# A change to a kernel

A Trainium2 kernel in raw Bass. Each change is traced through the code before it is run; then its result is given, and at the end why.

## The inputs

From the reference program:

~~~python
D_MODEL = 1024
BATCH = 1
SEQ = 256
DEPTH = 2
MLA_HEADS = 6
MLA_NOPE = 64
MLA_ROPE = 32
MLA_V = 64
MLA_Q_RANK = 256
MLA_KV_RANK = 128
ATTN_Q_BLOCK = 128
RET_HEADS = 5
RET_DK = 64
RET_DV = 64
RET_CHUNK = 128
MOBA_HEADS = 5
MOBA_DH = 64
MOBA_BLOCK = 256
MOBA_TOPK = 3
MOBA_Q_CHUNK = 64
ROPE_THETA = 10000.0
LN_EPS = 1e-5
RMS_EPS = 1e-6
D_FF = 2816
N_EXPERTS = 8
TOP_K = 2
D_FF_EXPERT = 3584
DN_ALPHA = (2 * DEPTH) ** 0.25
DN_BETA = (8 * DEPTH) ** -0.25
W_MLA_OUT = MLA_HEADS * MLA_V
W_RET_OUT = RET_HEADS * RET_DV
W_MOBA_OUT = MOBA_HEADS * MOBA_DH
MIX_WIDTH = W_MLA_OUT + W_RET_OUT + W_MOBA_OUT
IN_SIZES = (MLA_Q_RANK, MLA_KV_RANK, MLA_ROPE,
            RET_HEADS * RET_DK, RET_HEADS * RET_DK, RET_HEADS * RET_DV, RET_HEADS * RET_DV,
            MOBA_HEADS * MOBA_DH, MOBA_HEADS * MOBA_DH, MOBA_HEADS * MOBA_DH)
D_IN = sum(IN_SIZES)
N_DENSE = (DEPTH + 1) // 2
N_MOE = DEPTH // 2
DEPTH_2 = 1
N_MEM = 256
D_MIX = D_MODEL
D_SGU = D_MIX // 2
def setup_inputs(seed=0):
    out = dict(first_inputs(seed))
    for name, value in second_inputs(seed + 1).items():
        if name != "x":
            out[name + "_2"] = value
    return out
def setup_inputs(seed=0):
    import zlib
    import numpy as np
    out = dict(_drawn_inputs(seed))
    spreads = {}
    factors = {'q_norm_g': 8.0,
     'kv_norm_g': 4.52,
     'beta_mla': 5.297,
     'beta_moba': 7.538,
     'ffn1_norm_2': 6.266,
     'mix_norm_2': 3.067,
     'sgu_ln_g_2': 8.0,
     'sgu_ln_b_2': 8.0,
     'out_norm_a_2': 5.529,
     'out_norm_b_2': 5.196,
     'cross_norm_2': 8.0,
     'mem_norm_2': 8.0,
     'ffn2_norm_2': 8.0,
     'final_norm_2': 2.755}
    for name, (base, spread) in spreads.items():
        noise = np.random.default_rng([zlib.crc32(name.encode()), seed]).standard_normal(out[name].shape)
        drawn = base * np.exp(spread * noise) if base else spread * noise
        out[name] = __import__('jax').numpy.asarray(drawn.astype(out[name].dtype))
    for name, factor in factors.items():
        out[name] = (out[name] * factor).astype(out[name].dtype)
    return out
~~~

## The kernel

This version passes the check below. Parts that the changes do not touch are left out, as marked.

~~~python
from contextlib import ExitStack
from math import lcm
import numpy as np
import concourse.bass as bass
from concourse import mybir
ALU = mybir.AluOpType
ACT = mybir.ActivationFunctionType
F32 = mybir.dt.float32
F32R = mybir.dt.float32r
I32 = mybir.dt.int32
AX = mybir.AxisListType.X
P = 128
T = 2
S = T * P
D = 1024
# ... lines 16 to 18 left out
SPLIT = 3
LEAD = SPLIT - 1
FU = 256
UNROLL = lcm(RAW, SPLIT, 3) // 3
LB = 3 * UNROLL
# ... lines 24 to 29 left out
RET_H = MOBA_H = 5
# ... lines 31 to 35 left out
C_ROPE, C_PAIR, W_PAIR, C_RG = 384, 416, 384, 2336
O_RET, O_MOBA = 384, 704
D_FF, D_FFE, NE = 2816, 3584, 8
ROUTER = 2 * KD * NE
# ... lines 40 to 64 stand in the diff
PAIR_OF = {head: (p, s) for p, pair in enumerate(PAIRS) for s, head in enumerate(pair)}
WORK = (list(PAIRS[0]) + [("mla", n) for n in range(MLA_H)] + list(PAIRS[1]) + list(PAIRS[2]) + list(PAIRS[3])
        + list(PAIRS[4]))
# ... lines 68 to 119 left out
for _l in range(DEPTH):
# ... lines 121 to 123 left out
    STREAM += [("f0", ffn_widths(U_FF))] if _l == 0 else [("router", [ROUTER + 1024]), ("wk", [CW] * 3),
                                                         ("f1", ffn_widths(U_MOE))]
STREAM += [("f2", ffn_widths(U_FF)), ("in2", [KD // 2 * _w for _w in IN2_WIDTHS for _ in range(2)]),
           ("wv", PROJ * 2), ("out2", PROJ * 2), ("wq", PROJ * 2), ("xo", PROJ * 2), ("f3", ffn_widths(U_FF))]
AT, WIDTH = {}, []
for _name, _ws in STREAM:
# ... lines 130 to 137 stand in the diff
        if n == FOUR_HIGH.start:
            last[SPLIT] = n - SPLIT - 1
        home = min(range(SPLIT + (n in FOUR_HIGH)), key=lambda k: last[k])
        homes.append((home, n - last[home]))
# ... lines 142 to 147 stand in the diff
def _by_layer(*parts, skip=()):
# ... lines 149 to 189 left out
class Chunk:
    def __init__(self, base, it=0):
        self.raw = base % RAW
        self.split = base % SPLIT
        self.high, self.high_back = HIGH[base]
        self.width = WIDTH[base]
        self.base = base
        self.n = base + LB * it
        self.landed = 16 * (base // RAW + 1) + (16 * (LB // RAW)) * it
# ... lines 199 to 205 left out
def program(nc, stream, x_in, mem_in, pos_in, consts, route_in, cols_in, rows_in, ws_in, blank_in, out):
    with ExitStack() as ctx:
# ... lines 208 to 210 left out
        def sem(name):
            if name not in sems:
                sems[name] = ctx.enter_context(nc.semaphore(name))
            return sems[name]
# ... lines 215 to 218 left out
        def unit_sem(stage, kind):
            return sem(f"f1_{kind}" if stage == "f1" else kind)
# ... lines 221 to 268 left out
        small = sb("small", [P, 8, 16])
        lg = sb("lg", [P, 8, T, NE])
# ... lines 271 to 273 left out
        order = sb("order", [P, NE], I32)
# ... lines 275 to 279 left out
        sum_rows = nc.dram_tensor("sum_rows", ((NE - 1) * P, D), F32, kind="Internal").ap()
# ... lines 281 to 302 left out
        gexp = qkt[:, 0, 0:T * U_MOE].rearrange("p (n t) -> p n t", t=T)
# ... lines 304 to 322 left out
        def pair_columns(p, part, slot=0, heads=2):
            a = C_PAIR + W_PAIR * p + 2 * HD * part + HD * slot
# ... lines 325 to 327 left out
        hi_done = sem("hi_done")
# ... lines 329 to 339 stand in the diff
            return ap.bitcast(F32)
# ... lines 341 to 343 left out
        def _(sp):
            def load(c, row=None):
                if not (isinstance(c.n, int) and c.n < RAW):
                    sp.wait_ge(lo_done, c.n - RAW + 1)
                src = stream[c.n if row is None else row, :, 0:c.width]
# ... lines 349 to 387 stand in the diff
            sp.dma_start(ident, consts[:, CONST_AT["ident"][0]:CONST_AT["ident"][1]]).then_inc(sem("ident_in"), 16)
            sp.dma_start(bc[:, 1, :], rows_in[1, :].partition_broadcast(P)).then_inc(sem("rows1"), 16)
            n = 0
            while n < NCHUNK:
                if n == AT["f1"]:
# ... lines 393 to 403 left out
            for t in range(T):
                sp.wait_ge(sem("final"), t + 1)
                sp.dma_start(out[t * P:(t + 1) * P, :], r[:, t, :]).then_inc(sem("stored"), 16)
            sp.wait_ge(sem("stored"), 16 * T)
        @block.gpsimd
        def _(pool):
# ... lines 410 to 412 left out
            def rows(n, count, free, value):
                pool.wait_ge(*at(free[0], free[1], value))
# ... lines 415 to 461 left out
            def exchange_rows():
                def offset(n, t, c):
                    return bass.IndirectOffsetOnAxis(ap=rowi[:, n, t, c:c + 1], axis=0)
                def load(e):
                    if e > 1:
# ... lines 467 to 495 stand in the diff
                        pool.indirect_dma_start(yrow[:, t, c, :], None, sum_rows, offset(1, t, c)).then_inc(
# ... lines 497 to 511 left out
            def gating_norm():
# ... lines 513 to 524 left out
                pool.tensor_tensor(flat, flat, gate_b.unsqueeze(1).to_broadcast([P, T, 512]), ALU.add).then_inc(
# ... lines 526 to 533 left out
        def _(pe):
# ... lines 535 to 655 left out
            def ffn(name, units, ready=None, after=None):
# ... lines 657 to 677 left out
                def gate_up(a, b, ready=None):
                    for j, c in enumerate((a, b)):
                        chunk(c)
                        wh = high(c)[:, :].rearrange("p (k n) -> p k n", k=4)
                        wl = wlo[:, c.split, :].rearrange("p (k n) -> p k n", k=4)
                        for t in range(T):
                            for k in range(4):
                                kk = 4 * j + k
                                if ready and t == 0:
                                    split_done(ready, kk)
                                m = mm3(ps[t][:, :], xth[:, kk, t * P:(t + 1) * P], xtl[:, kk, t * P:(t + 1) * P],
                                        wh[:, k, :], wl[:, k, :], start=(kk == 0), stop=(kk == 7))
                        m.then_inc(used, 1)
                def down(c, u, first, last, tiles=range(T)):
# ... lines 692 to 697 left out
                    for t in tiles:
                        if last:
                            pe.wait_ge(*at(name, "ht", u + 1 + t))
                        for n in range(2):
# ... lines 702 to 705 left out
                            if last and n == 0 and name != "f1":
                                m.then_inc(sem(f"{('first', 'last')[t]}_half_{name}"), 1)
# ... lines 708 to 717 left out
                def unit(u, base, it, first):
# ... lines 719 to 763 left out
            def experts():
# ... lines 765 to 771 left out
                def turn_rows(e, g):
                    if g == 0:
                        pe.wait_ge(sem("xs_in"), 16 * e)
                    pe.wait_ge(sem("e_gx"), 2 * e + g)
# ... lines 776 to 797 left out
                def gate_up(e, bank, a, b, turned=None, behind=TURNED_BEHIND, first=False):
                    xh, xl, mine, mine_low = lane(e)
                    for j, c in enumerate((a, b)):
                        chunk(c)
                        if first:
                            pe.wait_ge(sem("e_gx"), j + 1)
                        wh = high(c)[:, :].rearrange("p (k n) -> p k n", k=4)
                        wl = wlo[:, c.split, :].rearrange("p (k n) -> p k n", k=4)
                        for k in range(4):
                            kk = 4 * j + k
                            m = mm3(ps[bank][:, :], xh[:, kk, mine], xl[:, kk, mine_low],
                                    wh[:, k, :], wl[:, k, :], start=(kk == 0), stop=(kk == 7))
                            if kk == behind and turned is not None:
                                turn(turned)
                        m.then_inc(used, 1)
                def down_few(c, u, q, first, last):
# ... lines 814 to 825 left out
                def down(c, u, q, first, last, final=False, halves=range(2)):
                    if 0 in halves:
                        chunk(c)
                        pe.wait_ge(sem("e_ht"), u + 1)
                    wh = high(c)[:, :].rearrange("p (k n) -> p k n", k=2)
                    wl = wlo[:, c.split, :].rearrange("p (k n) -> p k n", k=2)
                    cut = slice(P, 2 * P) if final else slice(0, P)
                    for n in halves:
                        for k in range(2):
                            m = mm3(ps[2 + 4 * q + n][:, :], hth[:, k, cut], htl[:, k, cut], wh[:, k, n * 512:(n + 1) * 512],
                                    wl[:, k, n * 512:(n + 1) * 512], start=first and k == 0, stop=last and k == 1)
                        if final and n == 0:
                            m.then_inc(sem("e_first_half"), 1)
                    if 1 in halves:
                        m.then_inc(used, 1)
                def turn(u):
                    pe.wait_ge(sem("e_h"), u + 1)
                    for k in range(2):
                        m = pe.transpose(ps[1][:, k * P:(k + 1) * P], hs[:, 0, k * P:(k + 1) * P], ident)
# ... lines 845 to 851 stand in the diff
                def scatter_last(t):
                    for n in range(2):
                        if t == 0:
# ... lines 855 to 863 stand in the diff
                    if j == 0:
                        pe.wait_ge(sem("e_gx"), 2 * (e + 1))
                    if s == GATES_TURN_AT:
                        turn_gates()
# ... lines 868 to 891 stand in the diff
                pe.wait_ge(*at("wk", "ev", 2))
                pe.wait_ge(sem("fold_eye"), 1)
# ... lines 894 to 909 stand in the diff
            def in2_part(g, j, t):
# ... lines 911 to 929 left out
            def dilated_step(i):
# ... lines 931 to 956 left out
                def outputs(n):
                    pt = probt[:, n % 2, :]
                    pe.wait_ge(*at("dil", "pt", n + 1))
                    if n >= 2:
                        pe.wait_ge(*at("dil", "o", n - 1))
                    col = C_PAIR2 + W_PAIR2 * (n // 2) + 2 * P + HD * (n % 2)
                    v = [h[:, t, col:col + HD] for t in range(T)]
                    o = ps[B_O + n % 2]
                    pe.matmul(o[:, 0:HD], pt[:, 0:P], v[0], start=True, stop=True)
                    pe.matmul(o[:, HD:2 * HD], pt[:, P:2 * P], v[0], start=True, stop=False)
                    pe.matmul(o[:, HD:2 * HD], pt[:, 2 * P:3 * P], v[1], start=False, stop=True).then_inc(sem("od"), 1)
# ... lines 968 to 1031 left out
            def mixer(l, xt_stage):
# ... lines 1033 to 1138 left out
                def outputs(i):
                    kind, n = WORK[i]
                    pt = probt[:, i % 2, :]
                    pe.wait_ge(*at(hd, "pt", i + 1))
                    if i >= 2:
                        pe.wait_ge(*at(hd, "o", i - 1))
                    if kind == "mla":
                        v = [vc[:, t, n, :] for t in range(T)]
                    else:
                        p, s = PAIR_OF[WORK[i]]
                        v = [h[:, t, pair_columns(p, 2, s, 1)] for t in range(T)]
                    o = ps[B_O + i % 2]
                    pe.matmul(o[:, 0:HD], pt[:, 0:P], v[0], start=True, stop=True)
                    pe.matmul(o[:, HD:2 * HD], pt[:, P:2 * P], v[0], start=True, stop=False)
                    pe.matmul(o[:, HD:2 * HD], pt[:, 2 * P:3 * P], v[1], start=False, stop=True).then_inc(sem("od"), 1)
# ... lines 1154 to 1225 left out
                first = AT[f"o{l}"] + 2
# ... lines 1227 to 1391 left out
        def _(act):
# ... lines 1393 to 1398 left out
            def hi(c):
                act.wait_ge(landed[c.raw], c.landed)
                if not (isinstance(c.n, int) and c.n < SPLIT):
                    act.wait_ge(used, c.n - c.high_back + 1)
                act.activation(high(c)[:, 0:c.width], raw[:, c.raw, 0:c.width], ACT.Copy).then_inc(hi_done, 1)
# ... lines 1404 to 1415 left out
            def split_x(stage, gain=None, kn=KD, dst=xth, banks=(0, 1, 2, 3), free=None, parts=None):
                if stage in SPREAD:
                    for k in range(KD):
# ... lines 1419 to 1421 left out
                        if free:
                            act.wait_ge(*free(k))
# ... lines 1424 to 1489 left out
            def ffn(name, units, scaled=None, aside=None, after=None):
                first_chunk = AT[name]
                def unit(u, base, it, chunks, banks=(0, 1), last=False, split=0):
# ... lines 1493 to 1496 left out
                    act.wait_ge(used, base + LB * it + 2)
# ... lines 1498 to 1528 left out
                cursor[0] = first_chunk + 3 * units - 1 + LEAD
            def experts():
                first_chunk = AT["f1"]
                def gathered(e, g):
                    act.wait_ge(sem("e_ga"), 2 * e + g + 1)
                    xh, _, mine, _ = lane(e)
# ... lines 1535 to 1564 stand in the diff
                        for t in range(T):
                            act.activation(x[:, t, :], x[:, t, :], ACT.Copy, scale=float(ALPHA)).then_inc(sem("x_scaled"), 1)
                    if s == GATES_TURN_AT:
                        act.wait_ge(sem("rt_turned"), 1)
                        act.activation(spread, ps[4][:, 0:S], ACT.Copy).then_inc(sem("rt_spread"), 1)
                    if s in GATHERS:
# ... lines 1571 to 1595 stand in the diff
                    gathered(0, g)
# ... lines 1597 to 1615 stand in the diff
            def softmax(stage, n, count):
# ... lines 1617 to 1629 left out
            def take_pair(stage, i, buf):
                act.activation(qkt[:, buf, 0:S], ps[B_TQ][:, 0:S], ACT.Copy)
                for slot in range(2):
                    rows = slice(HD * slot, HD * slot + HD)
                    if i > 0:
                        act.wait_ge(*at(stage, "s", i - 1 + slot))
# ... lines 1636 to 1649 left out
            def mixer(l):
# ... lines 1651 to 1666 left out
                def step(i):
# ... lines 1668 to 1686 left out
                    if i == MLA_SQUARES_AT:
                        act.wait_ge(*at(hd, "o", WORK.index(("mla", MLA_H - 1)) + 1))
# ... lines 1689 to 1743 left out
            for l in range(DEPTH):
# ... lines 1745 to 1747 left out
                if l == 1:
                    advance(AT["wk"] + 2)
                    act.wait_ge(sem("rt_max"), 1)
                    for t in range(T):
                        act.activation(lg[:, 1, t, :], lg[:, 0, t, :], ACT.Exp, bias=small[:, 0, t:t + 1]).then_inc(
# ... lines 1753 to 1766 left out
                        act.sem_inc(sem("e_oa"), NE + 1)
# ... lines 1768 to 1851 left out
        def _(dve):
# ... lines 1853 to 1858 left out
            def lo(c):
                dve.wait_ge(hi_done, c.n + 1)
                if c.high_back > SPLIT:
                    dve.wait_ge(used, c.n - SPLIT + 1)
                if c.base == AT["router"]:
                    dve.tensor_tensor(high(c)[:, KD * NE:ROUTER], raw[:, c.raw, 0:KD * NE],
                                      f32(high(c)[:, 0:KD * NE]), ALU.subtract)
                    dve.tensor_tensor(wlo[:, c.split, ROUTER:c.width], raw[:, c.raw, ROUTER:c.width],
                                      f32(high(c)[:, ROUTER:c.width]), ALU.subtract).then_inc(lo_done, 1)
                    return
                dve.tensor_tensor(wlo[:, c.split, 0:c.width], raw[:, c.raw, 0:c.width], f32(high(c)[:, 0:c.width]),
                                  ALU.subtract).then_inc(lo_done, 1)
# ... lines 1871 to 1998 left out
            def ffn(name, units, gated=False, scaled=None, aside=None, after=None):
                first_chunk = AT[name]
                def unit(u, base, it, chunks, banks=(0, 1), last=False, split=0):
# ... lines 2002 to 2053 left out
            def half_stats(t, n):
                dve.wait_ge(*at("f1", "resid", 2 * t + n + 1))
# ... lines 2056 to 2082 left out
            def experts():
                first_chunk = AT["f1"]
                def gathered(e, g):
                    dve.wait_ge(sem("e_gh"), 2 * e + g + 1)
                    xh, xl, mine, mine_low = lane(e)
                    turned = ps[4 + g if e == 0 else 4][:, :].rearrange("p (k s) -> p k s", k=4)
# ... lines 2089 to 2100 stand in the diff
                    dve.tensor_copy(r[:, q, 512:D], ps[3 + 4 * q][:, :]).then_inc(sem("e_od"), 1)
# ... lines 2102 to 2112 left out
                def add_second(t, n):
                    dve.wait_ge(sem("y_mixed"), 2 * t + n + 1)
# ... lines 2115 to 2129 stand in the diff
                    dve.tensor_tensor(hs[:, 0, :], sg[:, 0, :], ps[GU_BANKS[s % 2]][:, FU:2 * FU], ALU.mult).then_inc(sem("e_h"), 1)
                    if s in GATHERS:
                        gathered(*GATHERS[s])
                    if s == GATED_AT:
                        for t in range(T):
                            m = dve.tensor_scalar(gated[:, t], slots, lg[:, 6, t, NE - 1:NE], lg[:, 5, t, NE - 1:NE],
                                                  ALU.is_equal, ALU.mult)
                        m.then_inc(sem("rt_gated"), 1)
                    if s in SHARES_AT:
                        share_of_choice(SHARES_AT.index(s))
                    if s == ROWS_BACK_AT:
                        rows_back()
                    if final:
# ... lines 2143 to 2149 stand in the diff
                    if few:
                        dve.tensor_tensor(hth[:, 0:2, SLOTS_FEW:P], turned[:, :, 0:SLOTS_FEW],
# ... lines 2152 to 2154 left out
                            sem("e_ht"), 1)
                    if final:
# ... lines 2157 to 2163 stand in the diff
                            add_first(n // 2, n % 2)
                        if T <= n < 2 * T:
# ... lines 2166 to 2173 left out
                dve.sem_inc(sem("e_od"), 1)
# ... lines 2175 to 2178 left out
                gates_of_choices()
# ... lines 2180 to 2195 stand in the diff
                first_of_last_norm(scattered)
            def places_of_choices():
                dve.wait_ge(sem("rt_rank"), 1)
                link(dve.scalar_tensor_tensor(out=lg[:, 6], in0=ps[1][:, 32:48].rearrange("p (t e) -> p t e", t=T), scalar=1.0,
                                              in1=lg[:, 3], op0=ALU.add, op1=ALU.mult))
                link(dve.tensor_scalar(lg[:, 6], lg[:, 6], -1.0, None, ALU.add))
            def order_of_experts():
# ... lines 2203 to 2216 left out
                dve.tensor_copy(order[:, :], counts[:, 2]).then_inc(sem("rt_order"), 1)
# ... lines 2218 to 2251 left out
            def rows_back():
# ... lines 2253 to 2256 left out
                dve.tensor_copy(rowi[:, 1], lg[:, 7, :, 0:2]).then_inc(sem("rt_back"), 1)
# ... lines 2258 to 2277 left out
            def normed(stage, n, bank, col, count):
                dve.wait_ge(*at(stage, "od", n + 1))
                dve.wait_ge(*at(stage, "ri", count))
                dve.tensor_tensor(r[:, :, col:col + HD], ps[bank][:, 0:2 * HD].rearrange("p (t d) -> p t d", t=T),
                                  rinv[:, n, :].unsqueeze(2).to_broadcast([P, T, HD]), ALU.mult).then_inc(sem("o"), 1)
            def rotate_dilated(p):
# ... lines 2284 to 2290 left out
                dve.sem_inc(sem("rotated"), 1)
# ... lines 2292 to 2305 left out
            def mixer(l):
# ... lines 2307 to 2389 left out
                def step(i):
# ... lines 2391 to 2407 left out
                    if i == SUMS_AT:
                        dve.wait_ge(*at(hd, "o", WORK.index(("ret", RET_H - 1)) + 1))
# ... lines 2410 to 2443 left out
                dve.sem_inc(sem(f"kv{l}"), 1)
# ... lines 2445 to 2463 left out
            for slot in range(2):
                dve.memset(lone_keys[slot][HD * (1 - slot):HD * (2 - slot)], 0.0).then_inc(sem("blank_keys"), 1)
# ... lines 2466 to 2471 left out
            for l in range(DEPTH):
# ... lines 2473 to 2482 left out
                if l == 1:
# ... lines 2484 to 2486 left out
                    dve.tensor_reduce(small[:, 0, 0:T], lg[:, 0], AX, ALU.max, negate=True).then_inc(sem("rt_max"), 1)
# ... lines 2488 to 2494 left out
                    dve.scalar_tensor_tensor(out=flag[:, :], in0=small[:, 4, 1:2], scalar=NE - 1 - len(FEW) + 0.5,
                                             in1=small[:, 4, 2:3], op0=ALU.is_gt, op1=ALU.max).then_inc(sem("rt_flag"), 1)
# ... lines 2497 to 2502 left out
                    with dve.Else():
                        dve.sem_inc(sem("e_od"), NE + 1)
# ... lines 2505 to 2510 left out
                        for c in range(2):
# ... lines 2512 to 2525 stand in the diff
                        advance(AT["f2"] + LEAD - 1)
                        dve.wait_ge(used, AT["f1"] + 3 * U_MOE)
                        first_of_last_norm(dense_sum)
                    assert chained[0] == chained_by_experts
# ... lines 2530 to 2543 left out
            def angles_and_gating():
# ... lines 2545 to 2561 left out
                dve.tensor_tensor(ws, ws, const("tril").unsqueeze(1).to_broadcast([P, 8, P]), ALU.mult).then_inc(
# ... lines 2563 to 2706 left out
def lay_out_stream(a):
# ... lines 2708 to 2721 left out
    def ffn(name, gate, up, down):
        units = gate.shape[0] * gate.shape[2] // FU
        per = units // gate.shape[0]
        first_chunk = AT[name]
        for u in range(units):
# ... lines 2727 to 2729 left out
            first = first_chunk + max(3 * u - 1, 0)
            big[first] = v[:, 0:4].reshape(P, CW)
            big[first + 1] = v[:, 4:8].reshape(P, CW)
            last = first_chunk + (3 * u + 4 if u < units - 1 else 3 * u + 2)
            big[last] = down[e, c:c + FU].reshape(2, P, D).transpose(1, 0, 2).reshape(P, CW)
    first = np.cumsum([0, 256, 128, 32] + [320] * 7)
# ... lines 2736 to 2738 left out
    order = [np.arange(C_PAIR)]
    for pair in PAIRS:
        order += [head_columns(f"{kind} {part}", n) for part in "qkv" for kind, n in pair]
    order = np.concatenate(order + [head_columns("gate", n) for n in range(RET_H)])
# ... lines 2743 to 2778 left out
    order = [np.arange(2 * half_row)]
# ... lines 2780 to 2827 left out
~~~

## The check

Each version is built for the chip and then run in the instruction-level simulator with its race detector on. The run must end, and the outputs must be finite and agree with the reference within bounds. A version can fail by a data race, a semaphore race, a deadlock, NaN or inf, wrong values, a read of memory that it has not written, or a refusal by the build. The simulator fills memory that was never written with NaN and refuses most reads of bytes that still belong to an earlier tile. The race detector takes semaphore waits and drains, with what follows from them, as order. Queue order serves between TensorE's matmuls and transposes, except in the row-tile case below; on another engine it does not order a compute instruction's write after an earlier compute instruction's read, whatever the distance. It also counts as data races, when nothing orders them, two engines on one PSUM bank and 32-partition quadrant, reads included; two matmuls from different row tiles of one tiling mode into one bank and quadrant; and two Pool instructions in which different Q7 cores both read or both write the same 16 partitions, the cores being counted from each operand's start partition. A wait on an engine's compute instruction covers its earlier compute instructions. Most reads of SBUF or PSUM bytes last written under another tensor's name are refused, padding included.

## Change 1, to the kernel above

~~~diff
--- before.py
+++ after.py
@@ -40,25 +40,30 @@
 U_FF = D_FF // FU
 U_E = D_FFE // FU
 U_MOE = NE * U_E
-FEW = (2, 4, 6)
+FEW = (1, 3, 5)
 SLOTS_FEW = P // 2
-RANK_AT = (0, 1, 5, 2, 6, 3, 7, 4)
+RANK_AT = (0, 5, 1, 6, 2, 7, 3, 4)
 MIXED_AT = 8
 GU_BANKS, TURNED_BEHIND, FEW_TURNED_BEHIND = (0, 5), 1, 2
-def slot_of(e, j):
-    if e == 0 or e == NE - 1:
-        return U_E * e + j
-    return U_E * (2 * ((e - 1) // 2) + 1) + 2 * j + (e - 1) % 2
-SLOT = sorted(((e, j) for e in range(NE) for j in range(U_E)), key=lambda u: slot_of(*u))
+ALONE, COURSE = 4, (True, False, True, False, True, False, False)
+def order_of_units():
+    many = ((e, j) for e in range(NE) if e not in FEW for j in range(U_E))
+    few = ((e, j) for e in FEW for j in range(U_E))
+    units = [next(many) for _ in range(ALONE)]
+    for _ in range(U_E):
+        units += [next(few if small else many) for small in COURSE]
+    return units + list(many)
+SLOT = order_of_units()
+SLOT_OF = {unit: s for s, unit in enumerate(SLOT)}
+SAME_KIND = {e: [f for f in range(NE) if (f in FEW) == (e in FEW)] for e in range(NE)}
+ENDED = sorted(range(NE), key=lambda e: SLOT_OF[e, U_E - 1])
 FEW_BEFORE = [sum(_e in FEW for _e, _ in SLOT[:_s]) for _s in range(U_MOE)]
-GATED_AT, GATES_TURN_AT, X_SCALED_AT = slot_of(0, 6), slot_of(0, 8), slot_of(1, 7)
-SHARES_AT, ROWS_BACK_AT = (slot_of(1, 6), slot_of(1, 8)), slot_of(1, 9)
-GATHERS = {slot_of(0, 6): (1, 0), slot_of(0, 9): (1, 1), slot_of(0, 11): (2, 0), slot_of(0, 13): (2, 1)}
-for _e in range(3, NE):
-    _beside, _j = (_e - 1) // 2 * 2 - 1, 5 if _e % 2 else 9
-    for _g in range(2):
-        GATHERS[slot_of(_beside, _j + _g)] = (_e, _g)
-LOOPED = {slot_of(0, 2): 2, slot_of(NE - 1, 2): 2}
+GATED_AT, GATES_TURN_AT, X_SCALED_AT = 6, 8, 28
+SHARES_AT, ROWS_BACK_AT = (26, 30), 32
+GATHERS = {2: (1, 0), 3: (1, 1)}
+for _e in range(2, NE):
+    for _g, _ahead in enumerate((6, 4) if _e == 6 else (9, 7)):
+        GATHERS[SLOT_OF[_e, 0] - _ahead] = (_e, _g)
 NEG = -1e30
 PAIRS = ((("ret", 0), ("ret", 1)), (("ret", 2), ("ret", 3)), (("ret", 4), ("moba", 0)),
          (("moba", 1), ("moba", 2)), (("moba", 3), ("moba", 4)))
@@ -130,8 +135,8 @@
     AT[_name] = len(WIDTH)
     WIDTH += _ws
 NCHUNK = len(WIDTH)
-PAIRED = range(slot_of(1, 0), slot_of(NE - 1, 0))
-FOUR_HIGH = range(AT["f1"] + 3 * PAIRED.start + 2, AT["f1"] + 3 * PAIRED.stop - 1)
+FOUR_AT = range(ALONE + 2, ALONE + len(COURSE) * U_E)
+FOUR_HIGH = range(AT["f1"] + 3 * FOUR_AT.start + 2, AT["f1"] + 3 * FOUR_AT.stop - 1)
 def high_homes():
     last, homes = [-SPLIT, 1 - SPLIT, 2 - SPLIT, None], []
     for n in range(NCHUNK):
@@ -142,6 +147,7 @@
         last[home] = n
     return homes
 HIGH = high_homes()
+assert all(HIGH[n][0] == n % SPLIT for n in range(NCHUNK) if n not in FOUR_HIGH)
 DIL_CHUNKS = [AT["in2"] + 8 + n for n in range(7)] + [AT["wv"] + 2] + [AT["wv"] + 3] * 2 + [AT["out2"]]
 STREAM_LENGTH = [(_name, len(_ws)) for _name, _ws in STREAM]
 LAYERS = range(DEPTH)
@@ -329,11 +335,14 @@
         lo_done = sem("lo_done")
         used = sem("used")
         def lane(e):
+            a = SAME_KIND[e].index(e) % 2 * P
             if e in FEW:
-                a = (e // 2 - 1) % 2 * P
                 return mem_hi, mem_hi, slice(a, a + SLOTS_FEW), slice(a + SLOTS_FEW, a + P)
-            a = (e + 1) // 2 % 2 * P
             return xth, xtl, slice(a, a + P), slice(a, a + P)
+        def side(e):
+            return 0 if e in FEW else 1
+        def taken(e):
+            return ENDED.index(e) + 2
         def rows_of(e):
             return SLOTS_FEW if e in FEW else P
         def f32(ap):
@@ -349,39 +358,22 @@
                 sp.dma_start(raw[:, c.raw, 0:c.width], src).then_inc(landed[c.raw], 16)
             def load_experts():
                 first = AT["f1"]
-                last_down = 3 * U_E - 1
-                def base_of(e):
-                    return sp.value_load(order[0:1, e:e + 1], min_val=first, max_val=first + 3 * U_E * (NE - 1))
-                def load_slot(s, gate_up, down, it=0):
+                base_of = {0: first}
+                def load_slot(s):
                     base = first - 1 + 3 * s
-                    load(Chunk(base, it), gate_up)
-                    load(Chunk(base + 1, it), gate_up + 1)
-                    load(Chunk(base + 2, it), down)
+                    (e, j), (done, n) = SLOT[s], SLOT[s - 1]
+                    if s == ALONE:
+                        sp.wait_ge(sem("rt_order"), 1)
+                    if j == 0:
+                        base_of[e] = sp.value_load(order[0:1, e:e + 1], min_val=first, max_val=first + 3 * U_E * (NE - 1))
+                    load(Chunk(base), base_of[e] + 3 * j)
+                    load(Chunk(base + 1), base_of[e] + 3 * j + 1)
+                    load(Chunk(base + 2), base_of[done] + 3 * n + 2)
                 load(Chunk(first), first)
                 load(Chunk(first + 1), first + 1)
-                load_slot(1, first + 3, first + 2)
-                with sp.Fori(0, U_E // 2 - 1) as it:
-                    for j in (2, 3):
-                        load_slot(j, it * LB + first + 3 * j, it * LB + first + 3 * j - 1, it)
-                sp.wait_ge(sem("rt_order"), 1)
-                last = first
-                for e in range(1, NE - 1, 2):
-                    s = slot_of(e, 0)
-                    a, b = base_of(e), base_of(e + 1)
-                    load_slot(s, a, last + last_down)
-                    load_slot(s + 1, b, a + 2)
-                    with sp.Fori(0, U_E - 1) as it:
-                        load_slot(s + 2, a + it * 3 + 3, b + it * 3 + 2, it)
-                        load_slot(s + 3, b + it * 3 + 3, a + it * 3 + 5, it)
-                    last = b
-                s = slot_of(NE - 1, 0)
-                a = base_of(NE - 1)
-                load_slot(s, a, last + last_down)
-                load_slot(s + 1, a + 3, a + 2)
-                with sp.Fori(0, U_E // 2 - 1) as it:
-                    for j in (2, 3):
-                        load_slot(s + j, a + it * LB + 3 * j, a + it * LB + 3 * j - 1, it)
-                load(Chunk(first + 3 * U_MOE - 1), a + last_down)
+                for s in range(1, U_MOE):
+                    load_slot(s)
+                load(Chunk(first + 3 * U_MOE - 1), base_of[NE - 1] + 3 * U_E - 1)
             for t in range(T):
                 sp.dma_start(r[:, t, :], x_in[t * P:(t + 1) * P, :]).then_inc(sem(f"x_in{t}"), 16)
             sp.dma_start(bc[:, 0, :], rows_in[0, :].partition_broadcast(P)).then_inc(sem("rows0"), 16)
@@ -467,29 +459,30 @@
                         pool.wait_ge(sem("e_ga"), 2 * e)
                     pool.dma_start(xs, slot_rows[e * P:(e + 1) * P, :]).then_inc(sem("xs_in"), 16)
                 def store(e):
-                    pool.wait_ge(sem("e_oa"), e + 2)
-                    pool.wait_ge(sem("e_od"), e + 2)
-                    pool.dma_start(sum_rows[e * P:(e + 1) * P, :], r[:, e % 2, :]).then_inc(sem("y_out"), 16)
-                    pool.wait_ge(sem("y_out"), 16 * (e + 1))
-                    pool.sem_inc(sem("y_kept"), 1)
-                pool.sem_inc(sem("y_kept"), 2)
+                    pool.wait_ge(sem("e_oa"), taken(e))
+                    pool.wait_ge(sem("e_od"), taken(e))
+                    pool.dma_start(sum_rows[e * P:(e + 1) * P, :], r[:, side(e), :]).then_inc(sem("y_out"), 16)
+                    pool.wait_ge(sem("y_out"), 16 * (ENDED.index(e) + 1))
+                    pool.sem_inc(sem(f"y_kept{side(e)}"), 1)
                 pool.wait_ge(sem("blank"), 16 * (NE - 1))
                 pool.wait_ge(sem("rt_rows"), 1)
                 for t in range(T):
                     for c in range(2):
                         pool.indirect_dma_start(slot_rows, offset(0, t, c), x[:, t, :], None).then_inc(sem("xg_in"), 16)
                 pool.wait_ge(sem("xg_in"), 16 * 2 * T)
-                for e in range(1, 4):
-                    load(e)
+                load(1)
+                load(2)
+                load(3)
                 store(0)
-                for e in range(4, NE, 2):
-                    load(e)
-                    if e + 1 < NE:
-                        load(e + 1)
-                    for done in (e - 3, e - 2):
-                        store(done)
-                for done in (NE - 3, NE - 2):
-                    store(done)
+                load(4)
+                store(1)
+                load(5)
+                store(2)
+                load(6)
+                load(7)
+                for e in (3, 4, 6, 5):
+                    store(e)
+                pool.wait_ge(used, FOUR_HIGH.stop)
                 pool.wait_ge(sem("rt_back"), 1)
                 for t in range(T):
                     for c in range(2):
@@ -845,7 +838,7 @@
                     m.then_inc(sem("e_ut"), 1)
                 def turn_gates():
                     pe.wait_ge(sem("rt_gated"), 1)
-                    pe.wait_ge(sem("e_gx"), 3)
+                    pe.wait_ge(sem("e_gx"), 4)
                     for t in range(T):
                         m = pe.transpose(ps[4][:, t * P:(t + 1) * P], gated[:, t], ident)
                     m.then_inc(sem("rt_turned"), 1)
@@ -855,9 +848,9 @@
                             pe.wait_ge(sem("e_oa"), NE + 1 + n)
                         pe.matmul(ps[4 + 2 * t + n][:, :], spread[:, t * P:(t + 1) * P], r[:, 1, n * 512:(n + 1) * 512],
                                   start=True, stop=True).then_inc(sem("e_sc"), 1)
-                def slot(s, it=0):
+                def slot(s):
                     e, j = SLOT[s]
-                    u, base = s + 2 * it, first_chunk - 1 + 3 * s
+                    u, base = s, first_chunk - 1 + 3 * s
                     if s == 0:
                         gate_up(e, GU_BANKS[0], Chunk(first_chunk), Chunk(first_chunk + 1), first=True)
                         return
@@ -868,24 +861,26 @@
                     if e in FEW:
                         gate_up_few(e, GU_BANKS[s % 2], Chunk(base), Chunk(base + 1), u - 1)
                     else:
-                        gate_up(e, GU_BANKS[s % 2], Chunk(base, it), Chunk(base + 1, it), u - 1,
+                        gate_up(e, GU_BANKS[s % 2], Chunk(base), Chunk(base + 1), u - 1,
                                 FEW_TURNED_BEHIND if SLOT[s - 1][0] in FEW else TURNED_BEHIND)
                     if s in GATHERS:
-                        if GATHERS[s] == (1, 1):
+                        if GATHERS[s] == (2, 0):
                             pe.wait_ge(sem("rt_spread"), 1)
                         turn_rows(*GATHERS[s])
                     done, n = SLOT[s - 1]
-                    if n == 0 and done > 0:
-                        pe.wait_ge(sem("e_oa"), done)
-                        pe.wait_ge(sem("e_od"), done)
-                    if s == 1:
+                    if n == 0:
+                        k = SAME_KIND[done].index(done)
+                        free = taken(SAME_KIND[done][k - 1]) if k else 1
+                        pe.wait_ge(sem("e_oa"), free)
+                        pe.wait_ge(sem("e_od"), free)
+                    if (done, n) == (FEW[0], 0):
                         pe.wait_ge(*at("wk", "ev", 4))
                     if s == U_MOE - 1:
-                        down(Chunk(base + 2), u - 1, done % 2, False, False, halves=(0,))
+                        down(Chunk(base + 2), u - 1, side(done), False, False, halves=(0,))
                         turn(u)
-                        down(Chunk(base + 2), u - 1, done % 2, False, False, halves=(1,))
+                        down(Chunk(base + 2), u - 1, side(done), False, False, halves=(1,))
                         return
-                    (down_few if done in FEW else down)(Chunk(base + 2, it), u - 1, done % 2, n == 0, n == U_E - 1)
+                    (down_few if done in FEW else down)(Chunk(base + 2), u - 1, side(done), n == 0, n == U_E - 1)
                     if e in FEW:
                         fold_low(GU_BANKS[s % 2], s)
                 pe.wait_ge(sem("rt_one"), 1)
@@ -894,16 +889,8 @@
                 for g in range(2):
                     gather_first(g)
                 keys(FILL["gather"])
-                s = 0
-                while s < U_MOE:
-                    if s in LOOPED:
-                        with pe.Fori(0, LOOPED[s]) as it:
-                            slot(s, it)
-                            slot(s + 1, it)
-                        s += 2 * LOOPED[s]
-                    else:
-                        slot(s)
-                        s += 1
+                for s in range(U_MOE):
+                    slot(s)
                 down(Chunk(first_chunk + 3 * U_MOE - 1), U_MOE - 1, 1, False, True, final=True)
                 for t in range(T):
                     scatter_last(t)
@@ -1535,30 +1522,31 @@
                     turned = ps[4 + g if e == 0 else 4][:, :].rearrange("p (k s) -> p k s", k=4)
                     act.activation(xh[:, 4 * g:4 * g + 4, mine], turned[:, :, 0:rows_of(e)], ACT.Copy).then_inc(sem("e_gh"), 1)
                 def outputs(e, q, done):
-                    act.wait_ge(sem("y_kept"), e + 1)
+                    if e != SAME_KIND[e][0]:
+                        act.wait_ge(sem(f"y_kept{q}"), SAME_KIND[e].index(e))
                     act.wait_ge(*done)
                     if e in FEW:
                         act.activation(r[0:SLOTS_FEW, q, 0:512], ps[2 + 4 * q][SLOTS_FEW:P, :], ACT.Copy).then_inc(sem("e_fold"), 1)
                         act.activation(r[0:SLOTS_FEW, q, 512:D], ps[3 + 4 * q][SLOTS_FEW:P, :], ACT.Copy).then_inc(sem("e_oa"), 1)
                         return
                     act.activation(r[:, q, 0:512], ps[2 + 4 * q][:, :], ACT.Copy).then_inc(sem("e_oa"), 1)
-                def slot(s, it=0):
+                def slot(s):
                     e, j = SLOT[s]
                     few, final = e in FEW, s == U_MOE - 1
-                    u, base = s + 2 * it, first_chunk - 1 + 3 * s
+                    u, base = s, first_chunk - 1 + 3 * s
                     n = base + 3
-                    paired = s in PAIRED
-                    if not paired or s == PAIRED.start:
-                        hi(Chunk(n, it))
-                    if paired:
-                        hi(Chunk(n + 1))
+                    ahead, last_ahead = s in FOUR_AT, s == FOUR_AT.stop - 1
+                    if s == FOUR_AT.start:
+                        hi(Chunk(n))
+                    n += ahead
+                    hi(Chunk(n))
                     if few:
                         act.wait_ge(used, base + 2)
                         act.activation(fold, ps[GU_BANKS[s % 2]][SLOTS_FEW:P, :], ACT.Copy).then_inc(sem("e_lowrows"), 1)
-                        hi(Chunk(n + 2))
+                        hi(Chunk(n + 1))
                         act.wait_ge(sem("e_folded"), FEW_BEFORE[s] + 1)
                     else:
-                        act.wait_ge(used, base + LB * it + 2 + (s == 0))
+                        act.wait_ge(used, base + 2 + (s == 0))
                     act.activation(sg[:, 0, :], ps[GU_BANKS[s % 2]][:, 0:FU], ACT.Silu).then_inc(sem("e_sg"), 1)
                     if s == X_SCALED_AT:
                         act.wait_ge(sem("xg_in"), 16 * 2 * T)
@@ -1571,25 +1559,23 @@
                         gathered(*GATHERS[s])
                     if final:
                         hi_half(Chunk(n + 1), 0)
-                    elif paired and not few:
-                        hi(Chunk(n + 2))
-                    elif few and s < PAIRED.stop - 1:
-                        hi(Chunk(n + 3))
-                    elif not paired:
-                        for i in (1, 2):
-                            hi(Chunk(n + i, it))
+                    else:
+                        if not few:
+                            hi(Chunk(n + 1))
+                        if few or not ahead:
+                            hi(Chunk(n + 2))
                     act.wait_ge(sem("e_ut"), u + 1)
                     cut = slice(P, 2 * P) if final else slice(0, SLOTS_FEW) if few else slice(0, P)
                     turned = ps[1][:, 0:2 * P].rearrange("p (k s) -> p k s", k=2)
                     act.activation(hth[:, 0:2, cut], turned[:, :, 0:SLOTS_FEW] if few else turned, ACT.Copy).then_inc(
                         sem("e_hh"), 1)
-                    if paired and not few:
-                        hi(Chunk(n + 3))
+                    if ahead and not few and not last_ahead:
+                        hi(Chunk(n + 2))
                     if final:
                         hi_half(Chunk(n + 1), 1)
                     if s > 0 and SLOT[s - 1][1] == U_E - 1:
                         done = SLOT[s - 1][0]
-                        outputs(done, done % 2, (used, base + 3))
+                        outputs(done, side(done), (used, base + 3))
                 act.sem_inc(sem("e_oa"), 1)
                 act.activation(fold_eye, ident[0:SLOTS_FEW, 0:SLOTS_FEW], ACT.Copy).then_inc(sem("fold_eye"), 1)
                 for g in range(2):
@@ -1597,19 +1583,11 @@
                 advance(first_chunk + LEAD - 1)
                 for b in range(2, 4):
                     evac_turned("wk", kt, b, WK_BANKS)
-                s = 0
-                while s < U_MOE:
-                    if s in LOOPED:
-                        with act.Fori(0, LOOPED[s]) as it:
-                            slot(s, it)
-                            slot(s + 1, it)
-                        s += 2 * LOOPED[s]
-                    else:
-                        slot(s)
-                        s += 1
+                for s in range(U_MOE):
+                    slot(s)
                 cursor[0] = first_chunk + 3 * U_MOE - 1 + LEAD
                 advance(AT["f2"] + LEAD - 1)
-                act.wait_ge(sem("y_kept"), NE)
+                act.wait_ge(sem("y_kept1"), len(SAME_KIND[0]) - 1)
                 for n, done in ((0, (sem("e_first_half"), 1)), (1, (used, first_chunk + 3 * U_MOE))):
                     act.wait_ge(*done)
                     act.activation(r[:, 1, n * 512:(n + 1) * 512], ps[6 + n][:, :], ACT.Copy).then_inc(sem("e_oa"), 1)
@@ -2089,12 +2067,13 @@
                     dve.tensor_tensor(xl[:, 4 * g:4 * g + 4, mine_low], turned[:, :, 0:rows_of(e)],
                                       f32(xh[:, 4 * g:4 * g + 4, mine]), ALU.subtract).then_inc(sem("e_gx"), 1)
                 def outputs(e, q, done):
-                    dve.wait_ge(sem("y_kept"), e + 1)
+                    if e != SAME_KIND[e][0]:
+                        dve.wait_ge(sem(f"y_kept{q}"), SAME_KIND[e].index(e))
                     dve.wait_ge(*done)
                     if e in FEW:
                         dve.wait_ge(sem("e_fold"), FEW.index(e) + 1)
                         dve.tensor_tensor(r[0:SLOTS_FEW, q, 0:512], ps[2 + 4 * q][0:SLOTS_FEW, :], r[0:SLOTS_FEW, q, 0:512], ALU.add)
-                        dve.wait_ge(sem("e_oa"), e + 2)
+                        dve.wait_ge(sem("e_oa"), taken(e))
                         dve.tensor_tensor(r[0:SLOTS_FEW, q, 512:D], ps[3 + 4 * q][0:SLOTS_FEW, :], r[0:SLOTS_FEW, q, 512:D],
                                           ALU.add).then_inc(sem("e_od"), 1)
                         return
@@ -2115,15 +2094,15 @@
                     cut = slice(512 * n, 512 * n + 512)
                     dve.scalar_tensor_tensor(out=yrow[:, t, 0, cut], in0=yrow[:, t, 1, cut], scalar=share[:, t, 1:2],
                                              in1=yrow[:, t, 0, cut], op0=ALU.mult, op1=ALU.add).then_inc(sem("y_sum"), 1)
-                def slot(s, it=0):
+                def slot(s):
                     e, j = SLOT[s]
                     few, final = e in FEW, s == U_MOE - 1
-                    u, base = s + 2 * it, first_chunk - 1 + 3 * s
+                    u, base = s, first_chunk - 1 + 3 * s
                     n = base + 3
                     if final:
                         lo_half(Chunk(n), 0)
                     else:
-                        lo(Chunk(n, it))
+                        lo(Chunk(n))
                     if few:
                         lo(Chunk(n + 1))
                     dve.wait_ge(sem("e_sg"), u + 1)
@@ -2143,7 +2122,7 @@
                         lo_half(Chunk(n), 1)
                     else:
                         for i in range(2 if few else 1, 3):
-                            lo(Chunk(n + i, it))
+                            lo(Chunk(n + i))
                     dve.wait_ge(sem("e_hh"), u + 1)
                     cut = slice(P, 2 * P) if final else slice(0, P)
                     turned = ps[1][:, 0:2 * P].rearrange("p (k s) -> p k s", k=2)
@@ -2157,7 +2136,7 @@
                         lo(Chunk(n + 1))
                     if s > 0 and SLOT[s - 1][1] == U_E - 1:
                         done = SLOT[s - 1][0]
-                        outputs(done, done % 2, (used, base + 3))
+                        outputs(done, side(done), (used, base + 3))
                     if e == NE - 1 and j >= MIXED_AT:
                         n = j - MIXED_AT
                         if n < 2 * T:
@@ -2180,16 +2159,8 @@
                 gathered(0, 0)
                 gathered(0, 1)
                 advance(first_chunk + LEAD - 1)
-                s = 0
-                while s < U_MOE:
-                    if s in LOOPED:
-                        with dve.Fori(0, LOOPED[s]) as it:
-                            slot(s, it)
-                            slot(s + 1, it)
-                        s += 2 * LOOPED[s]
-                    else:
-                        slot(s)
-                        s += 1
+                for s in range(U_MOE):
+                    slot(s)
                 cursor[0] = first_chunk + 3 * U_MOE - 1 + LEAD
                 advance(AT["f2"] + LEAD - 1)
                 dve.wait_ge(sem("y_sum"), 2 * T)
@@ -2512,14 +2483,8 @@
                             share_of_choice(c)
                         rows_back()
                         for t in range(T):
-                            for e in (0, NE - 1):
-                                a = slot_of(e, 0)
-                                dve.tensor_copy(gexp[:, a:a + U_E, t], lg[:, 5, t, e:e + 1].to_broadcast([P, U_E]))
-                            a, b = slot_of(1, 0), slot_of(NE - 1, 0)
-                            m = dve.tensor_copy(
-                                gexp[:, a:b, t].rearrange("p (q j c) -> p q j c", j=U_E, c=2),
-                                lg[:, 5, t, 1:NE - 1].rearrange("p (q c) -> p q c", c=2).unsqueeze(2).to_broadcast(
-                                    [P, NE // 2 - 1, U_E, 2]))
+                            for u, (e, _) in enumerate(SLOT):
+                                m = dve.tensor_copy(gexp[:, u, t:t + 1], lg[:, 5, t, e:e + 1])
                         m.then_inc(sem("rt_gexp"), 1)
                         dve.wait_ge(sem("rt_gexp"), 1)
                         ffn("f1", U_MOE, gated=True)
~~~

### Trace

1. The hunks in order.
- Constants: `FEW`, `RANK_AT`, `SLOT`, `GATHERS`, the `_AT` slots.
- `FOUR_AT`/`FOUR_HIGH` and an assert on `HIGH`.
- `lane`, `side`, `taken`: halves of xth/xtl/mem_hi, r sides, counts of e_oa/e_od.
- SP: expert loads unrolled, row bases in `base_of`.
- Pool: load/store order, `y_kept0`/`y_kept1`, a new wait on `used`.
- PE: `e_gx` 4, rt_spread at (2,0), waits on the first down, banks 2/3 for few and 6/7 for many.
- ACT and DVE: hi schedule, outputs, loops unrolled.
- Dense path: gexp copies.

2. Schedule. U_E=14, U_MOE=112. Many has 70 units, few 42. Slots 0-3 are expert 0; 14 courses of 7 fill 4..101 with 42 few and 56 many; 10 many remain, 102..111. No `next` runs dry.
- First/last slots: e0 0/21, e1 4/34, e2 23/45, e3 36/67, e4 47/70, e5 69/99, e6 72/94, e7 96/111.
- ENDED = 0,1,2,3,4,6,5,7, so `taken` = 2,3,4,5,6,8,7,9 for e=0..7.
- RANK_AT gives ranks 5,6,7 to e=1,3,5, the smallest ones as before, and 4 to e7.

3. High homes: does the assert hold? FOUR_HIGH is f+20..f+304, 285 chunks. Its first takes home 3 (last = n-4), then the cycle is 3,A,B,C with A = start%3. Offset 284 is again home 3. At stop, A holds n-4 and is chosen; stop%3 = start%3 since 285 divides by 3. Stop+1 and stop+2 take B and C at distance 4, then distance 3 resumes. The assert holds, given modulo-3 homes before.

4. Are the hi calls each made once, in order?
- Slot 4 (few, not ahead): base+3, +4, +5. Slot 5: the same three.
- Slot 6 (few, start): base+3, +4, +5, +6.
- Slot 7 (many, ahead): its base+3 was slot 6's +6; it makes +4, +5, then +6 after e_hh.
- Slot 101: +4, +5 only, because of `not last_ahead`; slot 102 starts with its base+3, which is slot 101's +6.
- Slot 111 is not ahead, so n=base+3=f+335, the last down, and `hi_half(n+1)` is as before.
The sequence is complete.

5. Can hi or lo block? In slot 6, hi(base+6) needs used≥base+3, which the down before `fold_low` gives; e_folded has been awaited. hi(base+5) needs base+2, just awaited. DVE's lo(base+4) needs used base+2, lo(base+5) needs base+3, both given by PE in this slot. In slot 7, e_ut comes from the turn within the next gate_up, behind its first chunk; base+3 is split at DVE's slot start. Slot 101: hi(f+306) at distance 4 needs f+303 = base+1. No cycle appears.

6. Gathers: 2,3 | 14,16 | 27,29 | 38,40 | 60,62 | 66,68 | 87,89, in rising e, so the `2 * e + g` counts hold. First gate_ups at 4,23,36,47,69,72,96 all come later.
- Halves: many 0,2,4,6,7 take 0,P,0,P,0. Gather (4,0) at 38 overwrites e0's half, last read at 21; (7,0) at 87 overwrites e4's, read until 70. ACT waits e_ga of a later PE instruction, covering those reads.
- mem_hi: (5,0) at 60 follows e1's end at 34. (1,0) at 2 follows the keys matmuls in PE order.
- Slots 27, 29, 60, 62 are few slots: turn_rows comes before the down and fold, ACT's gathered after e_folded. Neither waits on the other in reverse.

7. ps[4]: `turn_gates` at 8 awaits e_gx 4, the DVE read of (1,1) at slot 3. Gather (2,0) at 14 awaits rt_spread. The bank is closed on both sides.

8. Pool order.
- load2 needs e_ga 4 (slot 3), load3 6 (slot 16), store0 slot 22, load4 e_ga 8 (29), store1 35, load5 40, store2 46, load6 62, load7 68, then stores 3,4,6,5.
- Gather (4,0) at 38 needs load4, behind store0 only; (5,0) at 60 needs load5, behind store1; (6,0) at 66 needs load6, behind e_ga 12 at 62.
- Store order equals ENDED, so `16 * (ENDED.index(e) + 1)` is exact.
- load1 needs rt_rows before PE leaves slot 2; its increment is not printed, but the routing calls visible stand ahead of the slots.

9. y_kept: outputs(3) at 68 awaits y_kept0≥1 (store1); outputs(4) at 71 y_kept1≥2 (store2, behind load5 at 40); outputs(6) at 95 ≥3 (store4); outputs(5) at 100 y_kept0≥2 (store3). Final: ≥4, stores 0,2,4,6. All reachable, and each guards the side it rewrites.

10. Banks: first downs at s=24,37,48,70,73,97 await taken of the previous same kind, 2,3,4,5,6,7; the outputs ran in slots 22,35,46,68,71,95. Expert 0 now starts banks 6/7 at s=1 with e_oa, e_od ≥1 and wk ev 2. WK_BANKS is not printed; ev 4 moved to s=5, where banks 2/3 are first written. That is consistent with wk's last two evacuations using 2/3, but not proved.

11. r[64:128, 0, :] is no longer written by expert 0, yet `store` sends all 128 rows. Does it read unwritten bytes? r was loaded whole by x_in and is written in the layers; few ranks stay below 64, so those rows are not gathered. Aliasing of r is not printed.

12. yrow: `pool.wait_ge(used, FOUR_HIGH.stop)` is f+305, reached by slot 101's down. DVE first needs the rows at slot 106 (e7 j=8). No deadlock, and the fourth buffer's last reader is covered. Store 5 is finished before the y DMAs, so later writers of r[:,0] behind them are ordered.

13. SP: base_of[e]+3j+2 ends at most at f+294+41, in the stream. rt_order is awaited at slot 4 before the first value_load. There are seven value_loads, as before; many static register expressions replace the loops, a build risk about registers that nothing printed decides.

14. Dense path: 224 [P,1] copies follow SLOT; the last increment covers the earlier ones. SP's dense rows come from `load_experts`; its call is in left-out lines.

15. Weighing: no fault is found in counts, homes, pool order or banks. The riskiest new access is expert 0's down into banks 6/7 at s=1, closed as far as printed by `free = ... else 1` with the waits on e_oa and e_od. The forecast is a pass, with residual risk in unseen bank aliases and SP registers.

Verdict before the run: it passes the check (chance of passing: 77 in 100).

### Result

The version passed the check. It also gave the right result on a Trainium2 chip.

## Why change 1 passed

A near version failed with a data race:

~~~text
RaceCondition: Single-core race (core 0)
READ(r) without proper synchronization with prior op WRITE(r) which is Activation instruction #904, but this READ is only synchronized with Activation instructions through #903.
Prior Instruction I-15181 : ACT Activation out=[dt.float32@r_set+512:[[2048, 64], [1, 512]]] in=[dt.float32@ps3_set+32768:[[512, 64], [1, 512]], 0, 1, 0] func=ActivationFunctionType.Copy  update:S[e_oa]++1
Current Instruction I-18402 : DVE TensorTensor wait:S[e_oa]>=7 out=[dt.float32@r_set+512:[[2048, 64], [1, 512]]] in=[dt.float32@ps3_set:[[512, 64], [1, 512]], dt.float32@r_set+512:[[2048, 64], [1, 512]]] op=AluOpType.add  update:S[e_od]++1
~~~

From that version to this one (the hunks that bear on the fault; 8 others are left out):

~~~diff
--- before.py
+++ after.py
@@ -2073,5 +2074,5 @@
                         dve.wait_ge(sem("e_fold"), FEW.index(e) + 1)
                         dve.tensor_tensor(r[0:SLOTS_FEW, q, 0:512], ps[2 + 4 * q][0:SLOTS_FEW, :], r[0:SLOTS_FEW, q, 0:512], ALU.add)
-                        dve.wait_ge(sem("e_oa"), e + 2)
+                        dve.wait_ge(sem("e_oa"), taken(e))
                         dve.tensor_tensor(r[0:SLOTS_FEW, q, 512:D], ps[3 + 4 * q][0:SLOTS_FEW, :], r[0:SLOTS_FEW, q, 512:D],
                                           ALU.add).then_inc(sem("e_od"), 1)
~~~

The riskiest place is where experts end out of number order. With `COURSE`, expert 6 ends at slot 94 and expert 5 at slot 99, so `ENDED` is 0,1,2,3,4,6,5,7. `e_oa` starts at 1 and rises once per output, making expert 6's output its 7th increment and expert 5's its 8th.

In DVE's `outputs`, expert 5's upper half adds `r[0:SLOTS_FEW, q, 512:D]`, which ACT has just copied from PSUM. This version waits `dve.wait_ge(sem("e_oa"), taken(e))`, and `taken(5)` is 8.

The near version kept `e + 2`, which is 7. Expert 6's increment meets that. The earlier `e_fold` wait covers only the copy of the lower half, which fits the message: synchronised through #903, while the write of `r` is #904, I-15181. The reader I-18402 shows `wait:S[e_oa]>=7`.

For the other few experts, 1 and 3, `e + 2` equals `taken(e)`, 3 and 5, so only expert 5 is exposed.

The rule comes from the check's text and the message: another engine's read must be ordered by a wait that covers the write, and 7 does not cover the 8th increment. The passing kernel before the change had experts ending in number order, so `e + 2` was right there.

The trace in hindsight. The forecast was right. Step 2 decided it, with `ENDED` and `taken` = 2,3,4,5,6,8,7,9, recounted and correct. Steps 8 and 10 applied these to the stores and to the first downs, but no step quoted DVE's own wait in `outputs`, the line the near version had wrong, and step 15 named expert 0's down as the riskiest access instead.



Steps 8, 10, 11 and 12 leaned on left-out lines: `rt_rows`, `WK_BANKS`, aliases of `r` and `yrow`. Step 13's doubt about SP registers and building is settled, since the version built and ran. The simulator pass and the right result on the chip leave the aliases untroubled in that run. Whether the check exercised step 14's dense path is not shown.

To carry over. When a change makes work items finish out of number order, recount every wait on a shared counter that is computed from the item's number, including waits between two engines inside one helper, not only those that free banks or start stores.
